# A change to a kernel

A Trainium2 kernel in Tile. Each change is traced through the code before it is run; then its result is given, and at the end why.

## The inputs

From the reference program:

~~~python
D_MODEL = 1024
BATCH = 1
SEQ = 1024
DEPTH = 1
CHUNK = 64
N_META = 16
Q_BLOCK = 128
N_PAD = Q_BLOCK - N_META
PREFIX = N_PAD + N_META
MIX_WIDTH = D_MODEL
RET_HEADS = 4
RET_DV = (MIX_WIDTH // 2) // RET_HEADS
RET_DK = RET_DV // 2
FOX_HEADS = 8
FOX_DH = (MIX_WIDTH // 2) // FOX_HEADS
D_FF = 2816
CONV_W = 3
ROPE_BASE = 10000.0
EPS = 1e-6
NEG = -1e30
RET_QK = RET_HEADS * RET_DK
RET_V = RET_HEADS * RET_DV
FOX_W = FOX_HEADS * FOX_DH
SPLIT_POINTS = (RET_QK, 2 * RET_QK, 2 * RET_QK + RET_V, 2 * RET_QK + 2 * RET_V,
                2 * RET_QK + 2 * RET_V + FOX_W, 2 * RET_QK + 2 * RET_V + 2 * FOX_W,
                2 * RET_QK + 2 * RET_V + 3 * FOX_W)
IN_WIDTH = 2 * RET_QK + 2 * RET_V + 3 * FOX_W + FOX_HEADS
kernel_name = "hymba_retention_fox_convffn_block"
_drawn_inputs = setup_inputs
def setup_inputs(seed: int = 0) -> dict:
    key = jax.random.key(seed)
    ks = jax.random.split(key, 13)
    f32 = jnp.float32
    return {
        "x": jax.random.normal(ks[0], (BATCH, SEQ, D_MODEL), f32),
        "meta_tokens": jax.random.normal(ks[1], (N_META, D_MODEL), f32),
        "attn_norm_g": 1.0 + 0.02 * jax.random.normal(ks[2], (DEPTH, D_MODEL), f32),
        "w_in": jax.random.normal(ks[3], (DEPTH, D_MODEL, IN_WIDTH), f32) * D_MODEL ** -0.5,
        "fox_forget_b": jax.random.uniform(ks[4], (DEPTH, FOX_HEADS), f32, 1.0, 5.0),
        "ret_norm_g": 1.0 + 0.02 * jax.random.normal(ks[5], (DEPTH, RET_V), f32),
        "w_out": jax.random.normal(ks[6], (DEPTH, MIX_WIDTH, D_MODEL), f32) * MIX_WIDTH ** -0.5,
        "ffn_norm_g": 1.0 + 0.02 * jax.random.normal(ks[7], (DEPTH, D_MODEL), f32),
        "w_up": jax.random.normal(ks[8], (DEPTH, D_MODEL, 2 * D_FF), f32) * D_MODEL ** -0.5,
        "conv_w": jax.random.normal(ks[9], (DEPTH, CONV_W, D_FF), f32) * CONV_W ** -0.5,
        "conv_b": 0.02 * jax.random.normal(ks[10], (DEPTH, D_FF), f32),
        "w_down": jax.random.normal(ks[11], (DEPTH, D_FF, D_MODEL), f32) * D_FF ** -0.5,
        "final_norm_g": 1.0 + 0.02 * jax.random.normal(ks[12], (D_MODEL,), f32),
    }
def setup_inputs(seed=0):
    import zlib
    import numpy as np
    out = dict(_drawn_inputs(seed))
    spreads = {}
    factors = {'attn_norm_g': 2.919,
     'ret_norm_g': 6.514,
     'ffn_norm_g': 4.136,
     'conv_b': 6.086,
     'final_norm_g': 2.891}
    for name, (base, spread) in spreads.items():
        noise = np.random.default_rng([zlib.crc32(name.encode()), seed]).standard_normal(out[name].shape)
        drawn = base * np.exp(spread * noise) if base else spread * noise
        out[name] = __import__('jax').numpy.asarray(drawn.astype(out[name].dtype))
    for name, factor in factors.items():
        out[name] = (out[name] * factor).astype(out[name].dtype)
    return out
~~~

## The kernel

This version passes the check below. Parts that the changes do not touch are left out, as marked.

~~~python
from contextlib import ExitStack, nullcontext
import numpy as np
import concourse.bass as bass
import concourse.tile as tile
from concourse import mybir
from concourse.bass import bass_isa
from concourse._compat import with_exitstack
F32 = mybir.dt.float32
F32R = mybir.dt.float32r
AF = mybir.ActivationFunctionType
ALU = mybir.AluOpType
PSUM = bass.MemoryType.PSUM
DRAM = bass.MemoryType.DRAM
P = 128
NM = 16
NF = 1024
NT = NM + NF
Q0 = 14
NQ = NT - Q0
KT = 8
NH_R = 4
NH_F = 8
NFT = 22
EPS = 1e-6
NEG = -1e30
CH_Q = [(0, 342), (342, 342), (684, 342)]
CX_T = [(0, 272), (272, 256), (528, 256), (784, 256)]
CX_Q = [(0, 258), (258, 256), (514, 256), (770, 256)]
TT = [(0, NM)] + [(NM + P * j, P) for j in range(8)]
KTILES = [(P * j, min(P, NT - P * j)) for j in range(9)]
S_AG, S_FG, S_LG, S_RG = 0, 8, 16, 24
S_CW, S_CB, S_FB, S_END = 28, 94, 116, 124
FX = {}
# ... lines 34 to 41 left out
RVW = [520, 512]
CHUNKS = [(14, 242), (256, 256), (512, 256), (768, 272)]
CW = 272
XG = [0, NM + 256, NM+512, NM+768, NT]
XT = [0, 3, 5, 7, 9]
RVE = "dve"
GL = [0, 0, 1, 1]
W1 = [1, 1, 1, 1, 1, 1, 1, 1]
XB = 4
RV = 3
LW = [[max(0, q + n - max(q, P * j)) for j in range(9) if P * j < q + n] for q, n in CHUNKS]
GRP = 2
NATIVE = (2, 3)
NA = 6
NB_ = 0
RB = 2
AHEAD = 1
ND = CHUNKS[3][0] - Q0
GP = 3
WARM = 9
WAB = 2
W0P = 3
NM_ = 2
SCALE = [[], [], [0, 1], [4, 5]]
SC6 = 1
SCP = 0
FIN = 1
FCH = [(0, 512), (512, 256), (768, 256)]
@with_exitstack
def tile_hymba_block(ctx, tc, xt, xn, wrv0, wrv1, wft, wout, wup, wdn, small, cst, rope, dtab, out):
    nc = tc.nc
    act, dve, pool, pe, sp = nc.scalar, nc.vector, nc.gpsimd, nc.tensor, nc.sync
    def f(t):
        return t.bitcast(F32)
    def mk(es, name, bufs=1, **kw):
        return es.enter_context(tc.tile_pool(name=name, bufs=bufs, reuse_waits="tile", **kw))
    cp = mk(ctx, "const")
    dr = ctx.enter_context(tc.tile_pool(name="dram", bufs=1, space=DRAM))
    eps_ = ExitStack()
    pj = mk(eps_, "psj", 3, space=PSUM)
    pq = mk(eps_, "psq", 3, space=PSUM)
    pv = mk(eps_, "psv", 2, space=PSUM)
    names = {id(pj): "psj", id(pq): "psq", id(pv): "psv"}
    mix_d = [dr.tile([P, NQ], F32, name=f"mix{k}") for k in range(KT)]
    def bank(pl):
        n = names[id(pl)]
        return pl.tile([P, 512], F32, tag=n, name=n)
    sm = cp.tile([P, S_END], F32, name="sm")
    idf = cp.tile([P, P], F32, name="idf")
    idr = cp.tile([P, P], F32R, name="idr")
    ones = cp.tile([P, 1], F32, name="ones")
    epsc = cp.tile([P, 1], F32, name="epsc")
    msk = cp.tile([P, P], F32R, name="msk")
    c_d = dr.tile([3, 9 * NH_F * P], F32, name="c_d")
    rts = [cp.tile([P, 9], F32, name=f"rts{i}") for i in range(len(XG) - 1)]
    r9 = cp.tile([P, 9], F32, name="r9")
    rT = cp.tile([9, P], F32, name="rT")
    def split(hi, lo, src, eng_lo):
        act.copy(hi, src)
        eng_lo.tensor_tensor(lo, src, f(hi), op=ALU.subtract)
    def rstd(d, n, src, scale, pl):
        pc, fc = (104, 10) if n == NT else (114, 9)
        ps = bank(pl)
        for c in range(fc):
            pe.matmul(ps[:pc, c:c + 1], lhsT=src[:, c::fc], rhs=ones, start=True, stop=True)
        r = cp.tile([P, 10], F32, tag="rst", name="rst", bufs=2)
        act.activation(r[:pc, :fc], ps[:pc, :fc], AF.Sqrt, bias=epsc[:pc], scale=scale)
        dve.reciprocal(r[:pc, :fc], r[:pc, :fc])
        sp.dma_start(d.rearrange("o (p c) -> (o p) c", c=fc), r[:pc, :fc])
# ... lines 111 to 113 left out
    def xbuf(ci, name):
        return xp.tile([P, KT * 272 if ci == 0 else 2 * NQ], F32R, tag="x0" if ci == 0 else "xc", name=name,
                       bufs=2 if ci == 0 else 6)
    xc = [[xbuf(ci, f"x{e}{ci}")[:, :KT * (b - a)].rearrange("p (k n) -> p k n", k=KT) for e in "hl"]
          for ci, (a, b) in enumerate(zip(XG, XG[1:]))]
    def X(e, k, a, n):
        ci = max(i for i in range(4) if XG[i] <= a)
        return xc[ci][e][:, k, a - XG[ci]:a - XG[ci] + n]
    wb = ExitStack()
    wf = mk(wb, "wf", 2)
    rb = wf.tile([P, NT], F32, name="rb", bufs=1)
    wge = ExitStack()
    wg = mk(wge, "wg", 2)
    def stage(nm, dt=F32):
        return sp_.tile([P, NT], dt, tag="st", name=nm)
    def load_ft(name, eng_lo, after=None):
        off = FX[name]
        hs, ls = [], []
        for half in range(2):
            raw = wf.tile([P, 512], F32, tag="raw", name="f_raw", bufs=RB)
            with tc.issue_after(after.ins) if after is not None else nullcontext():
                sp.dma_start(raw, wft[:, off + half * 512:off + (half + 1) * 512])
            h = wg.tile([P, 4, P], F32R, tag="fh", name="f_hi")
            l = wg.tile([P, 4, P], F32R, tag="fl", name="f_lo")
# ... lines 138 to 141 left out
    def proj_t(unit, chunks, t0):
        hs, ls = unit
        pss = []
        for a, n in chunks:
            pss.append(bank(pj)[:, :n])
            for k in range(KT):
                w_h, w_l = hs[k // 4][:, k % 4, :], ls[k // 4][:, k % 4, :]
                for i, (w_, e) in enumerate(((w_h, 0), (w_h, 1), (w_l, 0))):
                    pe.matmul(pss[-1], lhsT=w_, rhs=X(e, k, t0 + a, n),
                              start=(k == 0 and i == 0), stop=(k == KT - 1 and i == 2))
            yield pss[-1], (a, n)
    def proj_n(wt, k, ps, t0, c0, w):
        w_h, w_l = wt[k]
        x_h, x_l = X(0, k, t0, P), X(1, k, t0, P)
        pe.matmul(ps[:, :w], lhsT=x_h, rhs=w_h[:, c0:c0 + w], start=(k == 0), stop=False)
        pe.matmul(ps[:, :w], lhsT=x_h, rhs=w_l[:, c0:c0 + w], start=False, stop=False)
        pe.matmul(ps[:, :w], lhsT=x_l, rhs=w_h[:, c0:c0 + w], start=False, stop=(k == KT - 1))
    def load_rv(p, wr, pool_, k):
        w = RVW[p]
        raw = pool_.tile([P, 520], F32, tag="raw", name="rv_raw", bufs=RV)
        sp.dma_start(raw[:, :w], (wrv0, wrv1)[p][:, k * w:(k + 1) * w])
        h = wr.tile([P, 520], F32R, tag="rh", name="rv_hi", bufs=8)
        l = wr.tile([P, 520], F32R, tag="rl", name="rv_lo", bufs=8)
        split(h[:, :w], l[:, :w], raw[:, :w], (dve if RVE == "dve" or (RVE == "mix" and k % 2) else pool) if p == 0 else (dve, pool)[W1[k]])
        return h, l
    def forget_gates(bb, z):
        n = 9 * NH_F
        zf = z.rearrange("p a b -> p (a b)")
        t1, t2, t3, t4 = [bb.tile([P, n], F32, tag=f"fg{i}", name=f"fg{i}") for i in range(4)]
# ... lines 171 to 183 left out
        tri = bb.tile([P, 2 * P], F32, tag="tri", name="tri")
        sp.dma_start(tri, cst[:, P:3 * P])
        ps = bank(pq)
        pe.matmul(ps[:, :n], lhsT=tri[:, :P], rhs=t2, start=True, stop=True)
        pe.matmul(ps[:, n:2 * n], lhsT=tri[:, P:], rhs=t2, start=True, stop=True)
        cs = bb.tile([P, n], F32, tag="fg3", name="cs")
        cp_ = bb.tile([P, n], F32, tag="fg1", name="cp")
# ... lines 191 to 195 left out
        dve.tensor_tensor(cs[:, NH_F:], cs[:, NH_F:], cp_[:, :n - NH_F], op=ALU.subtract)
        pst = bank(pq)
        ct = bb.tile([P, 2 * P], F32, tag="tri", name="ct")
        for i in range(3):
            c_ = bb.tile([P, n], F32R, tag="fg0", name="cpc")
# ... lines 201 to 207 left out
    def head_sum(h, rs_, sq, c_):
        pool.partition_all_reduce(rs_, sq, P, bass_isa.ReduceOp.add)
        sp.dma_start(ro_d[h][:, c_], rs_[0:1, :])
    def head_rstd(h):
        r = cp.tile([P, 10], F32, tag="rst", name="rst", bufs=2)
        ro2 = ro_d[h].rearrange("o (p c) -> (o p) c", c=9)
        sp.dma_start(r[:114, :9], ro2)
        act.activation(r[:114, :9], r[:114, :9], AF.Sqrt, bias=epsc[:114], scale=1.0 / P)
        dve.reciprocal(r[:114, :9], r[:114, :9])
        sp.dma_start(ro2, r[:114, :9])
    def retention(p, wt, ps_first):
        rw = RVW[p] - 256
        ots = [gp.tile([P, NQ], F32, tag="g", name="ot") for _ in range(2)]
        dts = []
        for s in range(2):
            dt = bk.tile([P, 514], F32, tag="dt", name="dt", bufs=2)
            sp.dma_start(dt, dtab[2 * p + s])
            dts.append(dt)
        rss = [bb.tile([P, P], F32, tag="rs", name="rs", bufs=2) for _ in range(2)]
        r2s = [None, None]
        if p == 0:
            z = bk.tile([P, 9, NH_F], F32, tag="z", name="z")
            pool.memset(z, 200.0)
        ev = [0]
        for b in range(4):
# ... lines 233 to 239 left out
            for j in js:
                t0, r = TT[j]
                tb = bk.tile([P, 384], F32, tag="ropet", name="ropet", bufs=3)
                sp.dma_start(tb[:r], rope[p, :r, j * 384:(j + 1) * 384])
                if ps_first is not None and b == 0:
                    ps = ps_first[0][j]
                else:
                    ps = bank(pj)
                    for k in range(KT):
                        proj_n(wt, k, ps, t0, 0, rw)
                y = bk.tile([P, 4, 2, 32], F32, tag="ry", name="ry", bufs=2)
# ... lines 251 to 256 left out
                t1 = bk.tile([P, 4, 2, 32], F32, tag="rt1", name="rt1", bufs=2)
                t2 = bk.tile([P, 4, 2, 32], F32, tag="rt2", name="rt2", bufs=2)
# ... lines 259 to 263 left out
                nq = bk.tile([P, 384], F32R, tag="nq", name="nq", bufs=4)
                nk = bk.tile([P, 4, 64], F32R, tag="nk", name="nk", bufs=5)
# ... lines 266 to 273 left out
            for nm in ("ka", "qa", "ql", "kb", "qb"):
                if nm != "ql":
                    ops[nm] = bk.tile([P, CW], F32R, tag=nm, name=nm, bufs=2)
                def src(j, r):
                    nkf = nks[j].rearrange("p a b -> p (a b)")
                    return {"ka": nkf[:r, 0:P], "kb": nkf[:r, P:256], "qa": nqs[j][:r, 0:P],
                            "qb": nqs[j][:r, P:256], "ql": nqs[j][:r, 256:384]}[nm]
                ps = bank(pq)
                for j in js:
                    t0, r = TT[j]
# ... lines 284 to 292 left out
            for j in js:
                t0, r = TT[j]
                if ps_first is not None and b == 0:
                    ps = ps_first[1][j]
                else:
                    ps = bank(pj)
                    for k in range(KT):
                        proj_n(wt, k, ps, t0, rw, 256)
                vn = bk.tile([P, 2, 2, P], F32R, tag="vn", name="vn", bufs=5)
# ... lines 302 to 307 left out
            for s in range(2):
# ... lines 309 to 313 left out
                for (j, q_) in keys:
                    t0, r = TT[j]
                    n = g1 - q_
                    ps = bank(pq)
                    kc = slice(t0 - g0, t0 - g0 + P)
                    pe.matmul(ps[:, :n], lhsT=k2[:, kc], rhs=q2[:, q_ - g0:q_ - g0 + n], start=True, stop=False)
                    pe.matmul(ps[:, :n], lhsT=k2[:, kc], rhs=ql[:, q_ - g0:q_ - g0 + n], start=False, stop=True)
                    sf = bb.tile([P, 258], F32, tag="sf", name="sf", bufs=2)
                    sh = bb.tile([P, 258], F32R, tag="sh", name="sh", bufs=3)
                    sl = bb.tile([P, 258], F32R, tag="sl", name="sl", bufs=3)
# ... lines 324 to 327 left out
                    sls.append(sl)
                po = bank(pv)
                first = True
                if b > 0:
# ... lines 332 to 344 left out
                if b < 3:
                    pu = bank(pv)
                    for i, j in enumerate(js):
                        r = TT[j][1]
# ... lines 349 to 351 left out
                    R = rss[s]
                    tmp = bb.tile([P, P], F32, tag="rtmp", name="rtmp", bufs=1)
# ... lines 354 to 361 left out
                    r2 = bb.tile([P, P], F32R, tag=f"r2{s}", name="r2", bufs=2)
                    act.copy(r2[hs_], R[hs_])
                    dve.tensor_tensor(r2[ls_], R[hs_], f(r2)[hs_], op=ALU.subtract)
                    r2s[s] = r2
            if p == 0 and b == NB_:
                norms()
        def fin():
            for s in range(2):
                h = 2 * p + s
                sq = bb.tile([P, NQ], F32, tag="rsq", name="rsq") if p == 0 else stage("rsq")[:, :NQ]
# ... lines 372 to 375 left out
                else:
                    for hf in range(2):
                        c_ = slice(hf * NQ // 2, (hf + 1) * NQ // 2)
                        rs_ = bb.tile([P, NQ // 2], F32, tag="rss", name="rss")
# ... lines 380 to 389 left out
    qz = [[bk.tile([P, CW], F32R, name=f"qz{i}{s}") for s in range(2)] for i in range(2)]
# ... lines 391 to 393 left out
    warm = cp.tile([P, 1], F32, name="warm")
# ... lines 395 to 397 left out
    XW = max(b - a for a, b in zip(XG, XG[1:]))
    lx = []
    wt0 = []
    zt = xsp.tile([P, 640], F32R, name="zt")
    pool.memset(f(zt), 0.0)
    for _ in range(WARM):
        pe.matmul(bank(pv), lhsT=zt[:, 0:P], rhs=zt[:, P:], start=True, stop=True)
    pool.memset(r9, 0.0)
    for q_ in qz:
        pool.memset(f(q_[0])[64:P], 0.0)
        pool.memset(f(q_[1])[0:64], 0.0)
    for r_ in rts:
        pool.memset(r_, 1.0)
    ps_first = ([bank(pj) for _ in range(3)], [bank(pq) for _ in range(3)])
    def load_x(k, gi):
        c0, c1 = XG[gi], XG[gi + 1]
        n = c1 - c0
        xs = xsp.tile([P, XW], F32, tag="xs", name="xs", bufs=XB)[:, :n]
        lx.append(sp.dma_start(xs, xt[:, k * NT + c0:k * NT + c1]))
        if gi == 0:
            wt0.append(load_rv(0, wr, xsp, k))
        g = sm[:, S_AG + k:S_AG + k + 1]
        act.activation(xc[gi][0][:, k, :], xs, AF.Copy, scale=g)
        dve.scalar_tensor_tensor(xc[gi][1][:, k, :], xs, g, f(xc[gi][0])[:, k, :], op0=ALU.mult, op1=ALU.subtract)
    def rt_cols(gi):
        tiles = TT[XT[gi]:XT[gi + 1]]
        n = len(tiles)
        r_ = rts[gi][:, XT[gi]:XT[gi] + n]
        for i, (t0, r) in enumerate(tiles):
            xr = xsp.tile([P, 1024], F32, tag="xr", name="xr", bufs=2)
            lx.append(sp.dma_start(xr[:r], xn[t0:t0 + r, :]))
            act.activation(xr[:r], xr[:r], AF.Square, accum_out=r_[:r, i:i + 1])
        act.activation(r_, r_, AF.Sqrt, bias=epsc, scale=1.0 / 1024)
        dve.reciprocal(r_, r_)
# ... lines 432 to 450 left out
    ro_d = [dr.tile([1, NQ], F32, name=f"ro{h}") for h in range(4)]
    def norms():
        for i, r in enumerate(rts):
            dve.tensor_copy(r9[:, XT[i]:XT[i + 1]], r[:, XT[i]:XT[i + 1]])
        rb_d = dr.tile([1, NT], F32, name="rb_d")
        ps = bank(pv)
        pe.transpose(ps[:9, :P], r9, idf)
        act.copy(rT, ps[:9, :P])
        sp.dma_start(rb_d[:, 0:NM], rT[0:1, 0:NM])
        sp.dma_start(rb_d[:, NM:].rearrange("o (j p) -> (o j) p", p=P), rT[1:9, :])
        sp.dma_start(rb, rb_d.to_broadcast([P, NT]))
# ... lines 462 to 464 left out
    mixg_d = [dr.tile([P, NQ], F32, name=f"mixg{h}") for h in range(7)]
    def gate(h, gt, o, late=False):
        for ps, (a, n) in proj_t(load_ft(f"rg{h}", (dve, pool)[GL[h]], lx[-1] if h == 0 else None), CX_Q, Q0):
            dve.tensor_tensor(gt[:, a:a + n], ps, rb[:, Q0 + a:Q0 + a + n], op=ALU.mult)
        act.activation(gt, gt, AF.Silu)
        if late:
            sp.dma_start(o, ro_d[h].to_broadcast([P, NQ]))
            dve.tensor_tensor(gt, gt, o, op=ALU.mult)
            sp.dma_start(o, mix_d[h])
        dve.scalar_tensor_tensor(gt, gt, sm[:, S_RG + h:S_RG + h + 1], o, op0=ALU.mult, op1=ALU.mult)
        sp.dma_start(mixg_d[h] if late else mix_d[h], gt)
    def scale_rows(k):
        raw, rc = stage("sraw")[:, :NQ], stage("src")[:, :NQ]
        sp.dma_start(raw, mix_d[k])
        sp.dma_start(rc, ro_d[k].to_broadcast([P, NQ]))
        pool.tensor_tensor(raw, raw, rc, op=ALU.mult)
        sp.dma_start(mixg_d[k], raw)
    EARLY = 6
    units_w = ["fq0", "fk0", "fv0", "fq1", "fk1", "fv1", "rg2", "fq2", "fk2", "fv2", "rg3", "fq3", "fk3", "fv3"] + [f"wo{d}" for d in range(KT)]
    raws, wts, qst, kst = {}, {}, {}, {}
    def w_dma(u):
        if u < len(units_w):
            nm = units_w[u]
            src = wout[int(nm[2])] if nm[:2] == "wo" else wft[:, FX[nm]:FX[nm] + KT * P]
            raws[u] = []
            for hf in range(2):
                n = (NA - 4) * P if nm[:2] == "wo" and int(nm[2]) < EARLY and hf else 512
                raw = wf.tile([P, 512], F32, tag="raw", name="f_raw", bufs=RB)
                sp.dma_start(raw[:, :n], src[:, hf * 512:hf * 512 + n])
                raws[u].append((raw, n // P))
# ... lines 495 to 507 left out
    pS = mk(ef, "psS", 3, space=PSUM)
    pO, pj = (mk(ef, n, 2, space=PSUM) for n in ("psO", "psD"))
    pT = mk(ef, "psT", 1, space=PSUM)
    names.update({id(pS): "psS", id(pT): "psT", id(pO): "psO", id(pj): "psD"})
    fa = ExitStack()
    fp = mk(fa, "fp", 1, side="right")
# ... lines 514 to 516 left out
    HS = (slice(0, 64), slice(64, P))
    m7 = []
    k1, kB, q1, qB, qm = [[fp.tile([P, NT], F32R, name=f"{n}{s}") for s in range(2)]
# ... lines 520 to 527 left out
    vaH = [(fq, fp)[i].tile([P, 9, 3, 64], F32R, name=f"vaH{i}") for i in range(2)]
    vaL = [(fq, fp)[i].tile([P, 9, 3, 64], F32R, name=f"vaL{i}") for i in range(2)]
# ... lines 530 to 532 left out
    mxs = [fp.tile([P, 9, 3], F32, name=f"mx{i}") for i in range(2)]
    for t in mxs:
        pool.memset(t, NEG)
    rs_d = [dr.tile([1, NQ], F32, name=f"rs{i}") for i in range(2)]
    md = [dr.tile([2, 9 * P], F32, name=f"md{i}") for i in range(2)]
    def w_split(u):
        if u < len(units_w):
            wts[u] = []
            for raw, n in raws.pop(u):
                h = wg.tile([P, 4, P], F32R, tag="fh", name="f_hi")
                l = wg.tile([P, 4, P], F32R, tag="fl", name="f_lo")
                split(h[:, :n], l[:, :n], raw.rearrange("p (a b) -> p a b", b=P)[:, :n], dve)
                wts[u].append((h, l))
    def v_tiles(vst, p, g0, g1):
        T = bank(pT)
        for j in range(g0, g1):
            r = KTILES[j][1]
            pe.transpose(T[:r, (j - g0) * P:(j - g0 + 1) * P], vst[:, P * j:P * j + r], idf)
        for a, b, r in ((g0, min(g1, 8), P), (8, g1, NT - 8 * P)):
            if a < b:
                src = T[:r, (a - g0) * P:(b - g0) * P].rearrange("p (j s e) -> p j s e", s=2, e=64)
                hi, lo = vaH[p % 2][:r, a:b, 0::2, :], vaL[p % 2][:r, a:b, 0::2, :]
                act.copy(hi, src)
                dve.tensor_tensor(lo, src, f(hi), op=ALU.subtract)
    def gate_tail(h, gt):
        o = stage("aux")[:, :NQ]
        act.activation(gt, gt, AF.Silu)
        sp.dma_start(o, ro_d[h].to_broadcast([P, NQ]))
        def step1():
            dve.tensor_tensor(gt, gt, o, op=ALU.mult)
            sp.dma_start(o, mix_d[h])
        def step2():
            dve.scalar_tensor_tensor(gt, gt, sm[:, S_RG + h:S_RG + h + 1], o, op0=ALU.mult, op1=ALU.mult)
            sp.dma_start(mixg_d[h], gt)
        return [lambda: None, step1, lambda: None, step2]
    VT = ((0, 2), (2, 4), (4, 6), (6, 9))
    mt = {}
    def dense():
        late, c = [], 0
        def add(*x):
            nonlocal c
            if not late:
                c = 0
            late.extend(x)
        def tick():
            nonlocal c
            c += 1
            if late and c >= late[0][0]:
                late.pop(0)[1]()
                c = 0
        for u, nm in enumerate(units_w):
# ... lines 584 to 589 left out
            if kind in ("fq", "fk"):
                st = fq.tile([P, NT], F32, tag=kind, name=kind)
# ... lines 592 to 595 left out
            for ci, (a, n) in enumerate(chunks):
                ps = bank(pj)
                for k in range(KT):
                    w_h, w_l = (t[:, k % 4, :] for t in wts[u][k // 4])
                    for i, (w_, e) in enumerate(((w_h, 0), (w_h, 1), (w_l, 0))):
                        pe.matmul(ps[:, :n], lhsT=w_, rhs=X(e, k, t0 + a, n),
                                  start=(k == 0 and i == 0), stop=(k == KT - 1 and i == 2))
                        yield 120
                        tick()
# ... lines 605 to 622 left out
        for _, g in late:
# ... lines 624 to 628 left out
    def prep_k(h):
        p, s = divmod(h, 2)
        h_, o_ = HS[s], HS[1 - s]
        prep_c(h)
        act.copy(kB[s][h_], kst[p][h_])
        dve.tensor_tensor(k1[s][o_], kst[p][h_], f(kB[s])[h_], op=ALU.subtract)
        dup[0] = sp.dma_start(f(k1[s])[h_], f(kB[s])[h_])
    def prep_c(h):
        s = h % 2
        o = 64 - 64 * s
        cd = c_d.rearrange("i (j h p) -> i j h p", h=NH_F, p=P)
        sp.dma_start(f(kB[s])[o:o + 3, 0:NM], cd[:, 0, h, 0:NM])
        sp.dma_start(f(kB[s])[o:o + 3, NM:].rearrange("i (j p) -> i j p", p=P), cd[:, 1:9, h, :])
    def prep_q(h):
        p, s = divmod(h, 2)
        h_, o_ = HS[s], HS[1 - s]
        c = slice(Q0, NT)
        act.copy(q1[s][h_, c], qst[p][h_, c])
        sp.dma_start(f(qm[s])[h_, c], f(q1[s])[h_, c])
        dve.tensor_tensor(qB[s][h_, c], qst[p][h_, c], f(q1[s])[h_, c], op=ALU.subtract)
        dup[0] = sp.dma_start(f(q1[s])[o_, c], f(q1[s])[h_, c])
    def max_step(h, j):
# ... lines 651 to 654 left out
        for ci, a in enumerate(range(0, w, 512)):
            n = min(512, w - a)
            last = a + n == w
            ps = bank(pS)
            pe.matmul(ps[:R - q_, :n], lhsT=qm[s][:, t0 + q_:t0 + R], rhs=kB[s][:, a:a + n], start=True, stop=not last)
            if last:
                pe.matmul(ps[:R - q_, n - R:n], lhsT=msk[:, q_:R], rhs=idr[:, :R], start=False, stop=True)
            dve.tensor_reduce(mxs[s][:R - q_, j, ci:ci + 1], ps[:R - q_, :n], axis=mybir.AxisListType.X, op=ALU.max)
    def max_end(h):
        s = h % 2
        mf = fp.tile([P, 9], F32, tag="mf", name="mf", bufs=2)
        dve.tensor_reduce(mf, mxs[s], axis=mybir.AxisListType.X, op=ALU.max)
        m2 = fp.tile([P, 2, 9], F32R, tag="m2", name="m2", bufs=2)
        dve.tensor_scalar(m2[:, 0, :], mf, -1.0, None, op0=ALU.mult)
        dve.scalar_tensor_tensor(m2[:, 1, :], mf, -1.0, f(m2)[:, 0, :], op0=ALU.mult, op1=ALU.subtract)
        return m2
    def max_rows(h, m2):
        s = h % 2
        T = bank(pT)
        pe.transpose(T[:18, :P], f(m2).rearrange("p a b -> p (a b)"), idf)
        mr = fp.tile([18, P], F32, tag="mr", name="mr", bufs=1)
        act.copy(mr, T[:18, :P])
        sp.dma_start(md[s].rearrange("i (j p) -> (i j) p", p=P), mr)
        o = 64 - 64 * s + 3
        sp.dma_start(f(qB[s])[o:o + 2, Q0:P], md[s][:, 0:P - Q0])
        dup[0] = sp.dma_start(f(qB[s])[o:o + 2, P:NT], md[s][:, P:NT])
    def head_units(h):
        us = []
        for ci, (qs, qn) in enumerate(CHUNKS):
# ... lines 684 to 697 left out
    NU = len(units) // NH_F
    pt, po_ = {}, {}
    def part_s(t):
        h, ci, parts = units[t]
        s = h % 2
        ps = bank(pS)
        pf = fp.tile([P, 512], F32, tag="pf", name="pf", bufs=3)
        P2 = fp.tile([P, 2, 512], F32R, tag="P2", name="P2", bufs=4)
        spans = []
        for (i, q0, n, off) in parts:
            t0, r = KTILES[i]
            diag = q0 < t0 + r
            for e, (k_, q_) in enumerate(((k1, q1), (kB, qB))):
                pe.matmul(ps[:r, off:off + n], lhsT=k_[s][:, t0:t0 + r], rhs=q_[s][:, q0:q0 + n],
                          start=(e == 0), stop=(e == 1 and not diag))
            if diag:
                m = t0 + r - q0
                pe.matmul(ps[:r, off:off + m], lhsT=idr[:, :r], rhs=msk[:, q0 - t0:r], start=False, stop=True)
            if spans and spans[-1][0] == r:
                spans[-1][2] = off + n
            else:
# ... lines 719 to 724 left out
    def part_d(t):
        P2, pf, spans = pt[t]
        for r, a, b in spans:
            dve.tensor_tensor(P2[:r, 1, a:b], pf[:r, a:b], f(P2)[:r, 0, a:b], op=ALU.subtract)
    o_t = {}
    def part_v(t):
        h, ci, parts = units[t]
# ... lines 732 to 734 left out
        last_u = t + 1 == len(units) or units[t + 1][:2] != (h, ci)
        if (h, ci) not in po_:
            po_[h, ci] = bank(pO)
        po = po_[h, ci]
        for x, (i, q0, n, off) in enumerate(parts):
            r = KTILES[i][1]
            vH = vaH[p % 2][:r, i, s:s + 2, :].rearrange("p a b -> p (a b)")
            vL = vaL[p % 2][:r, i, s:s + 2, :].rearrange("p a b -> p (a b)")
            fin = last_u and x == len(parts) - 1
            for e, (v_, P_) in enumerate(((vH, 0), (vH, 1), (vL, 0))):
                pe.matmul(po[:, q0 - qs:qn], lhsT=v_, rhs=P2[:r, P_, off:off + n],
                          start=(i == 0 and e == 0), stop=(fin and e == 2))
        if not last_u:
            return
        h_, o_ = HS[s], HS[1 - s]
        if h not in o_t:
            o_t[h] = fp.tile([P, NQ], F32, tag="o", name="o", bufs=2)
# ... lines 752 to 760 left out
        if ci == 3:
            row = 64 - 64 * s
            sp.dma_start(rs_d[s], o[row:row + 1, :])
            sr = fp.tile([P, 9], F32, tag="sr", name="sr", bufs=2)
            sp.dma_start(sr[:114], rs_d[s].rearrange("o (p c) -> (o p) c", c=9))
            o_t[h] = (o, sr)
    def norm1(h):
        s = h % 2
        o, sr = o_t[h]
        dve.reciprocal(sr[:114], sr[:114])
        sp.dma_start(rs_d[s].rearrange("o (p c) -> (o p) c", c=9), sr[:114])
        rc = stage("rc")[:, :NQ] if wA[0] is None else wA[0].tile([P, NQ], F32, tag="rc", name="rc", bufs=1)
        sp.dma_start(rc[HS[s]], rs_d[s].to_broadcast([64, NQ]))
        o_t[h] = (o, rc)
    def norm2(h):
        p, s = divmod(h, 2)
        h_ = HS[s]
        o, rc = o_t.pop(h)
        dve.tensor_tensor(o[h_], o[h_], rc[h_], op=ALU.mult)
        if p < 3:
            sp.dma_start(mixg_d[4 + p][h_, :], o[h_])
        else:
            act.copy(m7[0][h_], o[h_])
            dve.tensor_tensor(m7[1][h_], o[h_], f(m7[0])[h_], op=ALU.subtract)
    def load_m(k, m):
        raw = f(m)[:, 1, :]
        with tc.issue_after(dup[0].ins):
            sp.dma_start(raw, mixg_d[k])
    def split_m(k):
        m = mt[k]
        split(m[:, 0, :], m[:, 1, :], f(m)[:, 1, :], dve)
    hres = [dr.tile([P, NQ], F32, name=f"hres{d}") for d in range(EARLY)]
    hst = {}
    def h_load(d):
        if d < EARLY:
            hst[d] = stage("hst")[:, :NQ] if wA[0] is None else wA[0].tile([P, NQ], F32, tag="hst", name="hst", bufs=3)
            sp.dma_start(hst[d], xt[:, d * NT + Q0:(d + 1) * NT])
    def fill(u0):
        pss = {}
        def part(d, ci, ks, first, stop):
            if first:
                pss[ci] = bank(pj)
            ps, (a, n) = pss[ci], CH_Q[ci]
            for k in ks:
                w_h, w_l = (t[:, k % 4, :] for t in wts[u0 + d][k // 4])
                for i, (w_, hl) in enumerate(((w_h, 0), (w_h, 1), (w_l, 0))):
                    pe.matmul(ps[:, :n], lhsT=w_, rhs=mt[k][:, hl, a:a + n],
                              start=(first and k == ks[0] and i == 0), stop=(stop and k == ks[-1] and i == 2))
                    yield 160
            if stop:
                dve.tensor_tensor(hst[d][:, a:a + n], ps[:, :n], hst[d][:, a:a + n], op=ALU.add)
# ... lines 812 to 834 left out
    ENG = {mybir.EngineType.PE, mybir.EngineType.DVE, mybir.EngineType.Activation, mybir.EngineType.Pool}
    LAG = 3
# ... lines 837 to 839 left out
    def run(upto):
        while done[0] < upto:
            c = next(dn, 0)
            if c == 0:
                done[0] = 1 << 60
            done[0] += c
    U = KT * 9 * 160
    V = U
    F = EARLY * 9 * NA * 160
    END = 11 * U + 3 * U + F + 2400
    g0 = 3 * U + U // 2
    GOAL = [g0 + (END - g0) * h // 8 for h in range(8)] + [1 << 50]
# ... lines 852 to 855 left out
    SPLIT = (4, 4, 5, 5, 6, 7, 8, 8, 9)
    with tc.manual_schedule(engines=ENG):
        for s_ in range(2):
            rs_ = fp.tile([P, NQ], F32, tag="o", name="rss", bufs=2)
# ... lines 860 to 877 left out
        for t in range(len(units) + LAG):
            h, at = divmod(t, NU)
            if h < 7:
                want = GOAL[h] + (GOAL[h + 1] - GOAL[h]) * (at + 1) // NU
            else:
                want = GOAL[7] + (END - GOAL[7]) * (t - 7 * NU + 1) // (NU + LAG)
            run((done[0] + want) // 2)
            if h == 6 and at == 4:
                fqs.close()
                wA[0] = mk(fqs, "wA", side="right")
            if h == 6 and at == 4:
                m7 += [mt[7][:, 0, :], mt[7][:, 1, :]]
            if h == 6 and at == 12:
                load_m(6, mt[6])
            if h == 7 and at == 4:
                split_m(6)
            if t < len(units):
                part_s(t)
            if 0 <= t - 1 < len(units):
                part_d(t - 1)
            if 0 < h and at == 6:
                norm1(h - 1)
            if 0 < h and at == 10:
                norm2(h - 1)
            if t < len(units):
                if h < 7:
                    if at == 0 and h > 0:
                        prep_q(h + 1)
                    if at == 1 and h > 0:
                        prep_k(h + 1)
                    for j in range(9):
                        if SPLIT[j] == at:
                            max_step(h + 1, j)
                    if at == SPLIT[8]:
                        m2 = max_end(h + 1)
                    if at == SPLIT[8] + 1:
                        max_rows(h + 1, m2)
            run(want)
            if t - LAG >= 0:
                part_v(t - LAG)
        run(1 << 50)
    fqs.close()
    fa.close()
    ef.close()
    pj = mk(ctx, "psj", 3, space=PSUM)
    pq = mk(ctx, "psq", 3, space=PSUM)
    pv = mk(ctx, "psv", 2, space=PSUM)
    names.update({id(pj): "psj", id(pq): "psq", id(pv): "psv"})
    hr_ = mk(ctx, "hr", side="right")
    H = [hr_.tile([P, NQ], F32, name=f"H{d}") for d in range(KT)]
    fh = ExitStack()
    hp = mk(fh, "hp", side="right")
    hss = [hp.tile([P, 2, NQ], F32R, name=f"hs{d}") for d in range(KT)]
    wo = mk(fh, "wo", side="right")
    acc2 = stage("acc2")[:, :NQ]
    ORD = (6, 7, 0, 1, 2, 3, 4, 5)
    CK = (KT - NA) * P
    def load_w(d):
        raw = wo.tile([P, CK], F32, tag="eraw", name="wo_raw", bufs=2)
        sp.dma_start(raw, wout[d][:, NA * P:])
        wh = wo.tile([P, CK], F32R, tag="eh", name="wo_h", bufs=2)
        wl = wo.tile([P, CK], F32R, tag="el", name="wo_l", bufs=2)
        split(wh, wl, raw, pool)
        return wh, wl
    def rest_mm(di, d, w):
        pss = [bank(pj if di % 2 == 0 else pq) for _ in CH_Q]
        k0 = NA if d < EARLY else 0
        for k in range(k0, KT):
            if d < EARLY:
                w_h, w_l = (w_[:, (k - NA) * P:(k - NA + 1) * P] for w_ in w)
            else:
                w_h, w_l = (w_[:, k % 4, :] for w_ in w[k // 4])
            for i, (w_, hl) in enumerate(((w_h, 0), (w_h, 1), (w_l, 0))):
                for ps, (a, n) in zip(pss, CH_Q):
                    pe.matmul(ps[:, :n], lhsT=w_, rhs=mt[k][:, hl, a:a + n],
                              start=(k == k0 and i == 0), stop=(k == KT - 1 and i == 2))
        return pss
    def rest_h(d, pss):
        for ps, (a, n) in zip(pss, CH_Q):
            dve.tensor_tensor(H[d][:, a:a + n], ps[:, :n], H[d][:, a:a + n], op=ALU.add)
        act.activation(hss[d][:, 0, :], H[d], AF.Copy, scale=sm[:, S_FG + d:S_FG + d + 1])
    def rest_l(d):
        dve.scalar_tensor_tensor(hss[d][:, 1, :], H[d], sm[:, S_FG + d:S_FG + d + 1], f(hss[d])[:, 0, :],
                                 op0=ALU.mult, op1=ALU.subtract)
    def rest_s(d):
        if d == ORD[0]:
            act.activation(acc2, H[d], AF.Square)
        else:
            sq = stage("sq3")[:, :NQ]
            act.activation(sq, H[d], AF.Square)
            (pool if d in (0, 2) else dve).tensor_tensor(acc2, acc2, sq, op=ALU.add)
    def up_w(ft):
        hs, ls = [], []
        for half in range(2):
            raw = wu.tile([P, 1024], F32, tag="raw", name="u_raw", bufs=2)
            h = wu.tile([P, 4, 2, P], F32R, tag="uh", name="u_hi")
            l = wu.tile([P, 4, 2, P], F32R, tag="ul", name="u_lo")
            sp.dma_start(raw, wup[ft, :, half * 1024:(half + 1) * 1024])
            split(h.rearrange("p a b c -> p (a b c)"), l.rearrange("p a b c -> p (a b c)"), raw, pool)
            hs.append(h)
            ls.append(l)
            if ft == 0:
                yield
        yield hs, ls
    def up_mm(w, ab, pss, chunks, t0):
        hs, ls = w
        for ki, k in enumerate(ORD):
            wh_, wl_ = hs[k // 4][:, k % 4, ab, :], ls[k // 4][:, k % 4, ab, :]
            for i, (w_, hl) in enumerate(((wh_, 0), (wh_, 1), (wl_, 0))):
                for ps, (a, n) in zip(pss, chunks):
                    pe.matmul(ps[:, :n], lhsT=w_, rhs=hss[k][:, hl, t0 + a:t0 + a + n],
                              start=(ki == 0 and i == 0), stop=(ki == KT - 1 and i == 2))
    rb2d = dr.tile([1, NQ], F32, name="rb2_d")
    ew = []
    with tc.manual_schedule(engines=ENG):
        for d in ORD:
            sp.dma_start(H[d], hres[d] if d < EARLY else xt[:, d * NT + Q0:(d + 1) * NT])
        for di, d in enumerate(ORD):
            if di in (0, 1):
                ew.append(load_w(di))
                w = wts[units_w.index(f"wo{d}")]
            else:
                w = ew.pop(0)
            pss = rest_mm(di, d, w)
            if 1 < di and di < EARLY:
                ew.append(load_w(di))
            rest_h(d, pss)
            if di:
                rest_l(ORD[di - 1])
                rest_s(ORD[di - 1])
            if di == 1:
                wb.close()
                wu = mk(fh, "wu", 2, side="right")
                w0 = up_w(0)
            if di in (4, 5):
                next(w0)
        rest_l(ORD[-1])
        pa0 = [bank(pj) for _ in CH_Q]
        w0 = next(w0)
        up_mm(w0, 0, pa0, CH_Q, 0)
        rest_s(ORD[-1])
        rstd(rb2d, NQ, acc2, 1.0 / 1024, pv)
    wa.close()
    fw = mk(ctx, "fw")
    rb2 = fw.tile([P, NQ], F32, name="rb2")
    sp.dma_start(rb2, rb2d.to_broadcast([P, NQ]))
    def up(ft):
        if ft == 0:
            w, pa = w0, pa0
        else:
            w = next(up_w(ft))
            pa = [bank(pj) for _ in CH_Q]
            up_mm(w, 0, pa, CH_Q, 0)
        at = fw.tile([P, NQ], F32, tag="at", name="at")
        for ps, (a, n) in zip(pa, CH_Q):
            dve.tensor_tensor(at[:, a:a + n], ps[:, :n], rb2[:, a:a + n], op=ALU.mult)
        cw = [sm[:, S_CW + 22 * i + ft:S_CW + 22 * i + ft + 1] for i in range(3)]
        ca = fw.tile([P, NF], F32, tag="ca", name="ca")
        act.activation(ca, at[:, 0:NF], AF.Copy, scale=cw[0])
        dve.scalar_tensor_tensor(ca, at[:, 1:1 + NF], cw[1], ca, op0=ALU.mult, op1=ALU.add)
        dve.scalar_tensor_tensor(ca, at[:, 2:2 + NF], cw[2], ca, op0=ALU.mult, op1=ALU.add)
        act.activation(ca, ca, AF.Silu, bias=sm[:, S_CB + ft:S_CB + ft + 1])
        chb = [(0, 512), (512, 512)]
        pb = [bank(pv) for _ in chb]
        up_mm(w, 1, pb, chb, 2)
        bt = fw.tile([P, NF], F32, tag="bt", name="bt")
        for ps, (a, n) in zip(pb, chb):
            dve.tensor_tensor(bt[:, a:a + n], ps[:, :n], rb2[:, 2 + a:2 + a + n], op=ALU.mult)
        dve.tensor_tensor(bt, bt, ca, op=ALU.mult)
        u = fw.tile([P, 2, NF], F32R, tag="u", name="u", bufs=2)
        act.copy(u[:, 0, :], bt)
        dve.tensor_tensor(u[:, 1, :], bt, f(u)[:, 0, :], op=ALU.subtract)
        wraw = fw.tile([P, 1024], F32, tag="draw", name="d_raw")
        sp.dma_start(wraw, wdn[ft])
        wh = fw.tile([P, 1024], F32R, tag="dh", name="d_hi", bufs=2)
        wl = fw.tile([P, 1024], F32R, tag="dl", name="d_lo", bufs=2)
        split(wh, wl, wraw, pool)
        return u, wh, wl
    def down_mm(ps, st, n, c0, d, first, stop):
        u, wh, wl = st
        w_h, w_l = wh[:, d * P:(d + 1) * P], wl[:, d * P:(d + 1) * P]
        pe.matmul(ps[:, :n], lhsT=w_h, rhs=u[:, 0, c0:c0 + n], start=first, stop=False)
        pe.matmul(ps[:, :n], lhsT=w_h, rhs=u[:, 1, c0:c0 + n], start=False, stop=False)
        pe.matmul(ps[:, :n], lhsT=w_l, rhs=u[:, 0, c0:c0 + n], start=False, stop=stop)
    def down_h(ps, c0, n, d):
        hsl = H[d][:, 2 + c0:2 + c0 + n]
        dve.tensor_tensor(hsl, hsl, ps[:, :n], op=ALU.add)
    def down(st, c0, n, d):
        ps = bank(pq)
        down_mm(ps, st, n, c0, d, True, True)
        down_h(ps, c0, n, d)
    prev = []
    for ft in range(NFT):
        prev.append(up(ft))
        if 0 < ft < NFT - 1:
            for d in range(KT):
                for c0 in (0, 512):
                    down(prev[0], c0, 512, d)
            prev.pop(0)
    fh.close()
    es = mk(ctx, "es", 2, side="right")
    on = es.tile([P, P], F32, name="on", bufs=1)
    pool.memset(on, 1.0)
    acs, prs, prb, fos, fr = {}, {}, {}, {}, {}
    def square(ci, d):
        c0, n = FCH[ci]
        hsl = H[d][:, 2 + c0:2 + c0 + n]
        if d == 0:
            acs[ci] = es.tile([P, 512], F32, tag="ac", name="ac3")[:, :n]
            act.activation(acs[ci], hsl, AF.Square)
        else:
            sq = es.tile([P, 512], F32, tag="sq4", name="sq4", bufs=4)[:, :n]
            act.activation(sq, hsl, AF.Square)
            pool.tensor_tensor(acs[ci], acs[ci], sq, op=ALU.add)
    def sums(ci):
        m = FCH[ci][1] // P
        ps = bank(pj)
        for j in range(m):
            pe.matmul(ps[:, j:j + 1], lhsT=acs[ci][:, j * P:(j + 1) * P], rhs=ones, start=True, stop=True)
        fr[ci] = es.tile([P, 4], F32, tag="fr", name="fr", bufs=3)[:, :m]
        act.activation(fr[ci], ps[:, :m], AF.Sqrt, bias=epsc, scale=1.0 / 1024)
    def spread(ci):
        dve.reciprocal(fr[ci], fr[ci])
        n = FCH[ci][1]
        prs[ci] = bank(pv)[:, :n]
        dgs = []
        for j in range(n // P):
            dgs.append(es.tile([P, P], F32, tag="dg", name="dg", bufs=4))
            act.activation(dgs[-1], idf, AF.Copy, scale=fr[ci][:, j:j + 1])
        return dgs
    def spread_mm(ci, dgs):
        for j, dg in enumerate(dgs):
            pe.matmul(prs[ci][:, j * P:(j + 1) * P], lhsT=on, rhs=dg, start=True, stop=True)
    def fo_tile(ci, d):
        n = FCH[ci][1]
        m = 512 // n
        if (ci, d // m) not in fos:
            fos[ci, d // m] = es.tile([P, m, n], F32, tag=f"fo{n}", name="fo", bufs=8)
        return fos[ci, d // m][:, d % m, :]
    def fo_store(ci, d):
        c0, n = FCH[ci]
        m = 512 // n
        if d % m == m - 1:
            sp.dma_start(out[(d + 1 - m) * P:(d + 1) * P, c0:c0 + n].rearrange("(a p) n -> p a n", p=P), fos[ci, d // m])
    def fo_dve(ci, d):
        c0, n = FCH[ci]
        dve.scalar_tensor_tensor(fo_tile(ci, d), H[d][:, 2 + c0:2 + c0 + n], sm[:, S_LG + d:S_LG + d + 1], prs[ci],
                                 op0=ALU.mult, op1=ALU.mult)
        fo_store(ci, d)
    def fo_act(ci, d):
        c0, n = FCH[ci]
        if ci not in prb:
            prb[ci] = es.tile([P, 512], F32, tag="prs", name="prs")[:, :n]
            act.copy(prb[ci], prs[ci])
        act.activation(fo_tile(ci, d), H[d][:, 2 + c0:2 + c0 + n], AF.Copy, scale=sm[:, S_LG + d:S_LG + d + 1])
    def fo_pool(ci, d):
        ot = fo_tile(ci, d)
        pool.tensor_tensor(ot, ot, prb[ci], op=ALU.mult)
        fo_store(ci, d)
    with tc.manual_schedule(engines=ENG):
        dgs = {}
        for ci, (c0, n) in enumerate(FCH):
            lead = 3 if ci == 0 else 0
            pss = [bank(pq) for _ in range(lead)]
            for d in range(lead):
                down_mm(pss[d], prev[0], n, c0, d, True, False)
            for d in range(KT):
                if d < lead:
                    ps = pss[d]
                else:
                    ps = bank(pq)
                    down_mm(ps, prev[0], n, c0, d, True, False)
                down_mm(ps, prev[1], n, c0, d, False, True)
                if ci and d == (3, 1)[ci - 1]:
                    sums(ci - 1)
                if ci and d == (5, 3)[ci - 1]:
                    spread_mm(ci - 1, dgs[ci - 1])
                down_h(ps, c0, n, d)
                square(ci, d)
                if ci and d == (3, 1)[ci - 1]:
                    dgs[ci - 1] = spread(ci - 1)
                if (ci, d) in ((1, 6), (1, 7), (2, 1), (2, 3), (2, 5)):
                    fo_dve(0, {(1, 6): 0, (1, 7): 1, (2, 1): 2, (2, 3): 3, (2, 5): 4}[ci, d])
        fo_act(1, 4)
        fo_act(1, 5)
        sums(2)
        for d in (5, 6, 7):
            fo_dve(0, d)
        fo_dve(1, 0)
        dgs[2] = spread(2)
        spread_mm(2, dgs[2])
        fo_act(1, 6)
        fo_act(1, 7)
        for d in (4, 5, 6, 7):
            fo_pool(1, d)
        for d in range(1, 4):
            fo_dve(1, d)
        for d in range(4, 8):
            fo_act(2, d)
        for d in range(4):
            fo_dve(2, d)
        for d in range(4, 8):
            fo_pool(2, d)
def _tables():
    f64 = np.float64
    inv = (np.float32(1.0) / (np.float32(10000.0) ** (np.arange(32, dtype=np.float32) / np.float32(32)))).astype(np.float32)
    t = np.arange(NT)
    ang = ((t + 112).astype(np.float32)[:, None] * inv[None, :]).astype(np.float32).astype(f64)
    cos, sin = np.cos(ang), np.sin(ang)
    blk0 = np.where(t < NM, NM, NM + 256 * ((t - NM) // 256))
    gam = 1.0 - 2.0 ** (-5.0 - np.arange(NH_R))
    rope = np.zeros((2, P, 9, 384), np.float32)
    for p in range(2):
        ws = [gam[2 * p + s] ** (t - blk0) for s in range(2)]
        ws += [gam[2 * p + s] ** (blk0 + 256 - t) * 0.125 for s in range(2)]
        cw = np.stack([w[:, None] * cos for w in ws], 1)
        sw = np.stack([np.stack([-w[:, None] * sin, w[:, None] * sin], 1) for w in ws], 1)
        row = np.concatenate([cw.reshape(NT, 128), sw.reshape(NT, 256)], 1)
        for j, (t0, r) in enumerate(TT):
            rope[p, :r, j] = row[t0:t0 + r]
    dtab = np.zeros((NH_R, P, 514), np.float32)
    n = np.arange(P)
    for h in range(NH_R):
        g = gam[h]
        gi = g ** -256.0
        k, q = n[:, None], n[None, :]
        same = (k // 64) == (q // 64)
        dtab[h, :, 0:128] = gi * np.where(q >= k, 1.0, np.where(same, g ** (2.0 * np.maximum(k - q, 0)), 0.0))
        dtab[h, :, 128:256] = gi
        k, q = np.arange(NM)[:, None], np.arange(Q0, Q0 + 258)[None, :]
        dtab[h, :NM, 256:514] = gi * np.where(q >= k, 1.0, g ** (2.0 * np.maximum(k - q, 0)))
    cst = np.zeros((P, 3 * P), np.float32)
    cst[:, 0:P] = np.eye(P)
    cst[:, P:2 * P] = n[:, None] <= n[None, :]
    cst[:, 2 * P:] = 1.0
    return cst, rope.reshape(2, P, 9 * 384), dtab
def _pack(inputs):
    a = {k: np.asarray(v) for k, v in inputs.items()}
    tr = lambda w: w.reshape(-1, P, w.shape[1]).transpose(1, 0, 2)
    xt = tr(np.concatenate([a["meta_tokens"], a["x"][0]], 0).T)
    W = a["w_in"][0]
    c = lambda s, n: list(range(s, s + n))
    pk = lambda cols: tr(W[:, cols]).reshape(P, -1)
    rv = [pk(c(128 * p, 128) + c(256 + 128 * p, 128) + (c(3072, 8) if p == 0 else []) + c(512 + 256 * p, 256))
          for p in range(2)]
    base = {"rg": 1024, "fq": 1536, "fk": 2048, "fv": 2560}
    wft = np.concatenate([pk(c(base[n[:2]] + 128 * int(n[2]), 128)) for n in FX], 1)
    wo = a["w_out"][0].reshape(8, P, 8, P).transpose(2, 1, 0, 3).reshape(8, P, 1024)
    wu = a["w_up"][0].reshape(8, P, 2, NFT, P).transpose(3, 1, 0, 2, 4).reshape(NFT, P, 2048)
    wd = a["w_down"][0].reshape(NFT, P, 1024)
    v = lambda x: x.reshape(-1, P).T
    sm = np.concatenate([v(a["attn_norm_g"][0]), v(a["ffn_norm_g"][0]), v(a["final_norm_g"]), v(a["ret_norm_g"][0])]
                        + [v(a["conv_w"][0][i]) for i in range(3)]
                        + [v(a["conv_b"][0]), np.broadcast_to(a["fox_forget_b"][0], (P, 8))], 1)
    cst, rope, dtab = _tables()
    ar = {"xt": xt.reshape(P, -1), "xn": np.concatenate([a["meta_tokens"], a["x"][0]], 0), "wrv0": rv[0], "wrv1": rv[1], "wft": wft, "wout": wo, "wup": wu, "wdn": wd, "small": sm,
          "cst": cst, "rope": rope, "dtab": dtab}
    return {k: np.ascontiguousarray(x) for k, x in ar.items()}
def kernel(**inputs):
    import concourse.bacc as _bacc
    from concourse.bass_utils import run_bass_kernel_spmd as _run
    nc = _bacc.Bacc("TRN2", target_bir_lowering=False, num_devices=1)
    arrays = _pack(inputs)
    args = [nc.dram_tensor(n, v.shape, mybir.dt.from_np(v.dtype), kind="ExternalInput").ap() for n, v in arrays.items()]
    o = nc.dram_tensor("out_0_dram", (NF, NF), F32, kind="ExternalOutput").ap()
    with tile.TileContext(nc, schedule_with_timeline_sim=True) as tc:
        tile_hymba_block(tc, *args, o)
    r = _run(nc, [arrays], core_ids=[0])
    got = r.results[0]["out_0_dram"]
    return np.ascontiguousarray(got.T).reshape(1, NF, NF)
~~~

## The check

Each version is built for the chip and then run in the instruction-level simulator with its race detector on. The run must end, and the outputs must be finite and agree with the reference within bounds. A version can fail by a data race, a semaphore race, a deadlock, NaN or inf, wrong values, a read of memory that it has not written, or a refusal by the build. The simulator fills memory that was never written with NaN and refuses most reads of bytes that still belong to an earlier tile. Tile gives a tile its slot at its first write; tiles of one tag take their slots in the order in which the code first writes them, while other ready work may be reordered; a deadlock over slots is found when the kernel is built.

## Change 1, to the kernel above

~~~diff
--- before.py
+++ after.py
@@ -1078,7 +1078,7 @@
     es = mk(ctx, "es", 2, side="right")
     on = es.tile([P, P], F32, name="on", bufs=1)
     pool.memset(on, 1.0)
-    acs, prs, prb, fos, fr = {}, {}, {}, {}, {}
+    acs, prs, prb, fos, fr, left = {}, {}, {}, {}, {}, {}
     def square(ci, d):
         c0, n = FCH[ci]
         hsl = H[d][:, 2 + c0:2 + c0 + n]
@@ -1117,8 +1117,10 @@
     def fo_store(ci, d):
         c0, n = FCH[ci]
         m = 512 // n
-        if d % m == m - 1:
-            sp.dma_start(out[(d + 1 - m) * P:(d + 1) * P, c0:c0 + n].rearrange("(a p) n -> p a n", p=P), fos[ci, d // m])
+        b = d // m
+        left[ci, b] = left.get((ci, b), m) - 1
+        if not left[ci, b]:
+            sp.dma_start(out[b * m * P:(b + 1) * m * P, c0:c0 + n].rearrange("(a p) n -> p a n", p=P), fos[ci, b])
     def fo_dve(ci, d):
         c0, n = FCH[ci]
         dve.scalar_tensor_tensor(fo_tile(ci, d), H[d][:, 2 + c0:2 + c0 + n], sm[:, S_LG + d:S_LG + d + 1], prs[ci],
@@ -1137,8 +1139,8 @@
     with tc.manual_schedule(engines=ENG):
         dgs = {}
         for ci, (c0, n) in enumerate(FCH):
-            lead = 3 if ci == 0 else 0
-            pss = [bank(pq) for _ in range(lead)]
+            lead = 6 if ci == 0 else 0
+            pss = [bank(pq if i < 3 else pj) for i in range(lead)]
             for d in range(lead):
                 down_mm(pss[d], prev[0], n, c0, d, True, False)
             for d in range(KT):
@@ -1148,35 +1150,34 @@
                     ps = bank(pq)
                     down_mm(ps, prev[0], n, c0, d, True, False)
                 down_mm(ps, prev[1], n, c0, d, False, True)
-                if ci and d == (3, 1)[ci - 1]:
+                if ci and d == (4, 2)[ci - 1]:
                     sums(ci - 1)
-                if ci and d == (5, 3)[ci - 1]:
+                if ci and d == (6, 4)[ci - 1]:
                     spread_mm(ci - 1, dgs[ci - 1])
                 down_h(ps, c0, n, d)
                 square(ci, d)
-                if ci and d == (3, 1)[ci - 1]:
+                if ci and d == (4, 2)[ci - 1]:
                     dgs[ci - 1] = spread(ci - 1)
-                if (ci, d) in ((1, 6), (1, 7), (2, 1), (2, 3), (2, 5)):
-                    fo_dve(0, {(1, 6): 0, (1, 7): 1, (2, 1): 2, (2, 3): 3, (2, 5): 4}[ci, d])
-        fo_act(1, 4)
+                if (ci, d) in ((1, 7), (2, 0), (2, 2), (2, 4), (2, 6)):
+                    fo_dve(0, {(1, 7): 0, (2, 0): 1, (2, 2): 2, (2, 4): 3, (2, 6): 4}[ci, d])
         fo_act(1, 5)
+        fo_act(1, 6)
         sums(2)
         for d in (5, 6, 7):
             fo_dve(0, d)
         fo_dve(1, 0)
         dgs[2] = spread(2)
         spread_mm(2, dgs[2])
-        fo_act(1, 6)
         fo_act(1, 7)
-        for d in (4, 5, 6, 7):
+        for d in (5, 6, 7):
             fo_pool(1, d)
-        for d in range(1, 4):
+        for d in range(1, 5):
             fo_dve(1, d)
-        for d in range(4, 8):
+        for d in range(5, 8):
             fo_act(2, d)
-        for d in range(4):
+        for d in range(5):
             fo_dve(2, d)
-        for d in range(4, 8):
+        for d in range(5, 8):
             fo_pool(2, d)
 def _tables():
     f64 = np.float64
~~~

### Trace

1. Hunks in order.
 - `left` joins the dictionaries as a Python counter.
 - `fo_store` now counts writes per block `b = d // m` and stores when the count reaches 0.
 - `lead` goes from 3 to 6 for ci = 0. `pss` takes three tiles of tag psq and three of tag psj.
 - `sums`/`spread` move to d = (4, 2) and `spread_mm` to d = (6, 4).
 - The in-loop `fo_dve(0, ·)` calls move to (1,7), (2,0), (2,2), (2,4), (2,6).
 - In the tail, d = 4 of chunks 1 and 2 moves from ACT/Pool to DVE. The `fo_act` and `fo_pool` ranges start at 5.

2. PSUM space. The live pools are psj 3, psq 3 and psv 2, which is 8 banks of 2 KiB. The change adds no pool and alters no `bufs`. The six lead tiles are `[P, 512]` F32, which is one whole bank each, and n = 512 at ci = 0 fits.

3. Can the six open groups damage one another? The Trainium skill's PSUM page says that a start clears the written bits of its whole bank in the quadrants touched. Each lead opens with `down_mm(pss[d], prev[0], n, c0, d, True, False)` in its own bank, and `down_mm(ps, prev[1], n, c0, d, False, True)` later finishes it there. For d = 0, 1, 2 the banks are the psq ones; for d = 3, 4, 5 the psj ones. While they are open, d = 6 writes `bank(pq)`, the slot of pss[0], which is already closed and read by `down_h` at d = 0. No second start reaches an open bank.

4. Who held the psj slots before? `up(21)` writes `pa = [bank(pj) for _ in CH_Q]`, read by the three `at` multiplies. pss[3..5] are the next three psj tiles and take those slots once the multiplies are done. The multiplies need only `pa` and `rb2`, so nothing waits in return on the leads. `prev` holds ft 20 and 21 at this point, because the `0 < ft < NFT - 1` block does not run for 21. The leads therefore use the `u`, `wh`, `wl` of ft 20, and both of the two slots per tag are legitimately live.

5. Slot cycle over psq in ci = 0: d = 6 needs pss[0], freed by `down_h` at d = 0; d = 7 needs pss[1], freed at d = 1. In ci = 1, d = 0 needs pss[2], freed at d = 2 of ci = 0. All those reads come earlier in the written order, and each depends only on a PE instruction that is earlier still.

6. `sums` also takes psj. `sums(0)` takes the slot of pss[3], `sums(1)` that of pss[4], `sums(2)` that of pss[5]. Their last readers are `down_h` at ci = 0, d = 3, 4, 5, all before (1,4). No wait turns back.

7. Chunk 1 by hand.
 - At d = 4 PE does `down_mm` and then `sums(0)`, which needs the Pool adds through square(0,7), all earlier.
 - ACT does the Sqrt into `fr[0]` and then square(1,4).
 - DVE does `down_h`, then `reciprocal(fr[0])`, and ACT writes four `dg` tiles.
 - At d = 6 PE runs `spread_mm(0)`; `dgs[0]` exists since d = 4.
 - At d = 7 `fo_dve(0, 0)` reads `prs[0]`, written at d = 6.
 No reader precedes its writer, and no engine's head waits on something behind it on another engine.

8. Chunk 2: `sums(1)` and `spread(1)` come at d = 2. `acs[1]` is complete after square(1,7). `dgs[1]` takes two of the four `dg` slots, last read by `spread_mm(0)` at (1,6). `spread_mm(1)` comes at d = 4, before any use of `prs[1]`. `acs[2]`, first written at (2,0), needs the slot of `acs[0]` (two buffers). Its last reader is now `sums(0)` at (1,4), later than before but still ahead of (2,0).

9. Tail and psv. `prs[2]` is the third of these tiles in two slots, so it waits for all readers of `prs[0]`. Those are `fo_dve(0, 0..4)` in the loop and `fo_dve(0, 5..7)` before `spread_mm(2)`. `fo_act` for chunk 0 never runs. On DVE these reads stand before `reciprocal(fr[2])`, so PE waits on work that is not waiting on PE. ACT's Sqrt in `sums(2)` follows `fo_act(1,5)` and `fo_act(1,6)`, which need only `prs[1]`. Closed.

10. Is every output written once?
 - Chunk 0: 0 to 4 in the loop, 5 to 7 after it.
 - Chunk 1: DVE 0, then `range(1, 5)`; ACT plus Pool 5, 6, 7.
 - Chunk 2: DVE `range(5)`; ACT plus Pool 5, 6, 7.
 That is eight each, with no omission or repeat.

11. Does the mixed block store too early? With n = 256, m = 2, and block 2 holds d = 4 and 5.
 - Chunk 1: `fo_act(1,5)` creates the tile and fills half 1. `fo_pool(1,5)` scales it and brings `left` from 2 to 1. `fo_dve(1,4)` fills half 0 and brings it to 0, and the DMA is emitted. The old test `d % m == m - 1` would have stored at `fo_pool(1,5)` without half 0; the counter closes that.
 - Chunk 2: `fo_dve(2,4)` comes first and `fo_pool(2,5)` emits the store.
 - Block 3 stores at Pool d = 7, blocks 0 and 1 at DVE d = 1 and 3.
 - Chunk 0 has m = 1, so each call gives 0 at once.
 The store reads the whole tile, so Tile orders it after the DVE and Pool writers of both halves.

12. The address `out[b * m * P:(b + 1) * m * P, ...]` for d = 5, m = 2 is rows 512 to 768, equal to the old `(d + 1 - m) * P` form. The rearrange still gives a = m.

13. Other slots: `fo256` has 4 + 4 tiles in 8 buffers and `fo512` has 8 in 8, so their new first-write order needs no release. `prb[1]` is copied by `fo_act(1,5)` and `prb[2]` by `fo_act(2,5)`, two tiles in two slots, each ahead of its `fo_pool`. Pool reads only SBUF (`ot`, `prb`), and `fo_dve` has one PSUM tensor, `prs`. Both are legal by the PSUM page.

14. Forecast: no fault emerges. The riskiest new access is the store of block 2, filled by two engines, and `if not left[ci, b]:` closes it. Next is the reuse of psj by leads and sums, closed by `down_h` of d = 3 to 5 preceding each `sums`. A pass is expected.

Verdict before the run: it passes the check (chance of passing: 94 in 100).

### Result

The version passed the check.

## Why change 1 passed

A near version read memory that it had not written, or went out of bounds:

~~~text
RuntimeError: Attempt to read data for sbuf tensor fo_13413 (id: 1270) accessed memory that's potentially conflicting with
  - hs6_7576 (line 930, id: 915)
~~~

From that version to this one:

~~~diff
--- before.py
+++ after.py
@@ -1079,5 +1079,5 @@
     on = es.tile([P, P], F32, name="on", bufs=1)
     pool.memset(on, 1.0)
-    acs, prs, prb, fos, fr = {}, {}, {}, {}, {}
+    acs, prs, prb, fos, fr, left = {}, {}, {}, {}, {}, {}
     def square(ci, d):
         c0, n = FCH[ci]
@@ -1118,6 +1118,8 @@
         c0, n = FCH[ci]
         m = 512 // n
-        if d % m == m - 1:
-            sp.dma_start(out[(d + 1 - m) * P:(d + 1) * P, c0:c0 + n].rearrange("(a p) n -> p a n", p=P), fos[ci, d // m])
+        b = d // m
+        left[ci, b] = left.get((ci, b), m) - 1
+        if not left[ci, b]:
+            sp.dma_start(out[b * m * P:(b + 1) * m * P, c0:c0 + n].rearrange("(a p) n -> p a n", p=P), fos[ci, b])
     def fo_dve(ci, d):
         c0, n = FCH[ci]
~~~

The risky place is block 2 of chunk 1, where n = 256 and m = 2, so one `fo` tile holds d = 4 and d = 5. The change gives d = 5 to ACT and Pool, and d = 4 to DVE. In written order `fo_act(1, 5)` and `fo_pool(1, 5)` come before `fo_dve(1, 4)`.

The near version kept `if d % m == m - 1:`, which is true at `fo_pool(1, 5)`. Its DMA reads the whole tile while half 0 has no writer yet. The message says that a read of `fo_13413` meets bytes of `hs6_7576`: the `hs` tiles lie in the pool that `fh.close()` released, and `es` opens after that on the same side. The message does not print the block; chunk 1, block 2 is likely, since it is the only one whose odd half finishes first. In chunk 2 `fo_dve(2, 4)` precedes `fo_pool(2, 5)`.

Here `left[ci, b] = left.get((ci, b), m) - 1` goes 2 to 1 at Pool and 1 to 0 at DVE, so `if not left[ci, b]:` emits the store after both halves. The rule, from the stated check and the message, is that most reads of bytes still belonging to an earlier tile are refused. The earlier kernel kept the old test safely because d = 4 and d = 5 were both Pool's, in rising order.

On a chip. No chip run of this version is shown, and a pass in the simulator leaves that open.

The trace in hindsight. The forecast was right. Step 11 decided it: it found the early store that the old test would make, and the counter that prevents it, as the near run bears out.

Four steps contain false words. Step 3, "While they are open, d = 6 writes `bank(pq)`": PE has issued the closing `down_mm` of all six leads, d = 0 to 5, before it starts d = 6, so none is open then. Step 5, "each depends only on a PE instruction": `down_h` also reads `H[d]`, which earlier DVE adds wrote. Step 4, "The multiplies need only `pa` and `rb2`": they also write `at`, a tag with one slot in `fw`, so they wait for the readers of the previous `at`. Step 9, "`fo_act(1,5)` and `fo_act(1,6)`, which need only `prs[1]`": both read `H[d]` and `sm`, and `fo_act(1,6)` reads no `prs`, since `prb[1]` already exists. None of these alters the order found.

The pass settles the slot-cycle doubts of steps 4 to 9 for this build. No step rested on left-out lines.

To carry over. When a change moves one half of a shared output tile to another engine's later call, replay the written order and check that the store is emitted after the last half written, not after the highest index.
